# A change to a kernel

A Trainium2 kernel in raw Bass. Each change is traced through the code before it is run; then its result is given, and at the end why.

## The inputs

From the reference program:

~~~python
D_MODEL = 1024
BATCH = 1
SEQ = 256
DEPTH = 2
HEAD_DIM = 64
BRANCH_WIDTH = D_MODEL // 2
MIX_WIDTH = 2 * BRANCH_WIDTH
IN_WIDTH = 4 * MIX_WIDTH
N_HEADS_A = BRANCH_WIDTH // (2 * HEAD_DIM)
N_HEADS_B = BRANCH_WIDTH // HEAD_DIM
N_HEADS_C = BRANCH_WIDTH // HEAD_DIM
N_HEADS_D = BRANCH_WIDTH // HEAD_DIM
DIL_PAIRS = ((128, 1), (512, 4), (2048, 16))
MOBA_BLOCK = 256
MOBA_TOPK = 3
MOBA_CHUNK = 32
Q_BLOCK = 128
N_EVEN = (DEPTH + 1) // 2
N_ODD = DEPTH // 2
EPS = 1e-6
NEG_INF = -1e30
kernel_name = 'hybrid_diff_dilated_moba_stickbreak'
_drawn_inputs = setup_inputs
def setup_inputs(seed: int = 0) -> dict:
    key = jax.random.key(seed)
    ks = jax.random.split(key, 15)
    f32 = jnp.float32
    def nrm(k, shape, sd):
        return jax.random.normal(k, shape, f32) * sd
    return {
        'x': nrm(ks[0], (BATCH, SEQ, D_MODEL), 1.0),
        'c': nrm(ks[1], (BATCH, D_MODEL), 1.0),
        'norm_w': 1.0 + nrm(ks[2], (DEPTH, D_MODEL), 0.02),
        'w_mod': nrm(ks[3], (DEPTH, D_MODEL, 3 * D_MODEL), 0.5 * D_MODEL ** -0.5),
        'b_mod': nrm(ks[4], (DEPTH, 3 * D_MODEL), 0.02),
        'w_in': nrm(ks[5], (DEPTH, D_MODEL, IN_WIDTH), D_MODEL ** -0.5),
        'w_out': nrm(ks[6], (DEPTH, MIX_WIDTH, D_MODEL), MIX_WIDTH ** -0.5),
        'a_q_norm': 1.0 + nrm(ks[7], (N_EVEN, HEAD_DIM), 0.02),
        'a_k_norm': 1.0 + nrm(ks[8], (N_EVEN, HEAD_DIM), 0.02),
        'a_lambda': nrm(ks[9], (N_EVEN, 4, HEAD_DIM), 0.1),
        'a_subln': 1.0 + nrm(ks[10], (N_EVEN, 2 * HEAD_DIM), 0.02),
        'b_q_norm': 1.0 + nrm(ks[11], (N_EVEN, HEAD_DIM), 0.02),
        'b_k_norm': 1.0 + nrm(ks[12], (N_EVEN, HEAD_DIM), 0.02),
        'c_q_norm': 1.0 + nrm(ks[13], (N_ODD, HEAD_DIM), 0.02),
        'c_k_norm': 1.0 + nrm(ks[14], (N_ODD, HEAD_DIM), 0.02),
    }
def setup_inputs(seed=0):
    import zlib
    import numpy as np
    out = dict(_drawn_inputs(seed))
    spreads = {}
    factors = {'norm_w': 8.0,
     'b_mod': 3.503,
     'a_q_norm': 8.0,
     'a_k_norm': 8.0,
     'a_lambda': 8.0,
     'a_subln': 8.0,
     'b_q_norm': 8.0,
     'b_k_norm': 8.0,
     'c_q_norm': 8.0,
     'c_k_norm': 8.0}
    for name, (base, spread) in spreads.items():
        noise = np.random.default_rng([zlib.crc32(name.encode()), seed]).standard_normal(out[name].shape)
        drawn = base * np.exp(spread * noise) if base else spread * noise
        out[name] = __import__('jax').numpy.asarray(drawn.astype(out[name].dtype))
    for name, factor in factors.items():
        out[name] = (out[name] * factor).astype(out[name].dtype)
    return out
~~~

## The kernel

This version passes the check below. Parts that the changes do not touch are left out, as marked.

~~~python
import math
from contextlib import ExitStack
import concourse.bass as bass
from concourse import mybir
F32 = mybir.dt.float32
F32R = mybir.dt.float32r
BF16 = mybir.dt.bfloat16
ALU = mybir.AluOpType
ACT = mybir.ActivationFunctionType
P = 128
D = 1024
S = 256
LAYERS = 2
KB = D // P
HD = 64
EPS = 1e-6
SCALE = HD ** -0.5
MASKED = 1e30
LAMBDA_INIT = 0.8 - 0.6 * math.exp(-0.3 * 0)
CHUNK = 512
UNIT = 256
KH = KB // 2
RAW = 6
PIECES = 3
AHEAD = 2
MAPW = 384
IN_UNITS = 16
UNITS = 20
SLOTS = 2 * UNITS
CHUNKS = UNITS // 2
ORDER = (1, 0, 2, 5, 4, 6, 3, 7)
K1, Q1, V1, K2, Q2, V2, G1, G2 = range(8)
FIRST_MAP = (11, 23)
FIRST_D = 21
TURN_LAG, PV_LAG = 2, 3
TRI_LAG, PV_LAG_D = 2, 3
GATE_AT = (26, 28, 30, 32)
SUBLN_AT = (24, 26)
MOD_AT = {(0, 2 + 3 * g // 2): divmod(g, 4) for g in range(24)}
MOD_AT.update({(1, 4 + 2 * g): divmod(24 + g, 4) for g in range(8)})
MOD_SUM_LAG = 2
MOD_SUM_AT = {(layer, h + MOD_SUM_LAG): i for (layer, h), (i, step) in MOD_AT.items() if step == 3}
MOD_PE = (3, 7)
R_C, R_NORM, R_BMOD = 0, KB, KB + LAYERS * KB
R_QK = R_BMOD + LAYERS * 3 * KB
R_SUBLN = R_QK + 6
ROWS = R_SUBLN + 1
C_ID, C_MEAN, C_HEAD, C_MEAN128, C_TRI, C_NEG = (P * i for i in range(6))
C_DIST, C_CAUSAL, C_DIL = (P * 6 + S * i for i in range(3))
C_LATE = 2 * P
CONSTS = P * 6 + S * 3
V_A, V_B, V_GATE = 0, 2 * KB, 4 * KB
V_QK = 6 * KB
V_SUBLN = V_QK + 6
V_CACT = V_SUBLN + 1
V_TMP = V_CACT + KB
V_LAM = V_TMP + 8
V_EPS = V_LAM + 8
V_N = V_EPS + 2
def work(h):
    if 0 <= h - 2 * IN_UNITS < 4:
        return IN_UNITS + h % 2, (h - 2 * IN_UNITS) // 2
    return h // 2, h % 2
def lo_first(layer, h):
    return h >= 2 * IN_UNITS or h % 2 == 1 and h < 24
def stored_at(h):
    return [h - 36] if 36 <= h < 39 else []
def done(n):
    return SLOTS * (n // UNITS) + next(h for h in range(SLOTS) if work(h) == (n % UNITS, 1)) + 1
def maps_at(layer, h, lag=0):
    out = []
    for m in range(16 if layer == 0 else 8):
        if h == FIRST_MAP[m // 8] + m % 8 + lag - (m == 15 and lag == PV_LAG):
            out.append(m)
    return out
def sticks_at(layer, h, lag=0):
    h -= lag
    return [h - FIRST_D] if layer == 1 and 0 <= h - FIRST_D < 8 else []
def head_of(layer, m):
    if layer == 0 and m < 8:
        return m // 2 if m % 2 else None
    return m - 4 if layer == 0 else 12 + m
def normed(layer, u):
    return u < IN_UNITS and u // 2 in ((K1, Q1, K2, Q2) if layer == 0 else (K1, Q1))
def norms():
    out = []
    for layer in range(LAYERS):
        out.append((layer, -1, "rms", 0))
        for h in range(SLOTS):
            if h % 2 and h >= 3 and normed(layer, (h - 3) // 2):
                out.append((layer, h, "unit", (h - 3) // 2))
            if layer == 0 and h in SUBLN_AT:
                out.append((layer, h, "subln", SUBLN_AT.index(h)))
    return out
NORMS = norms()
def norm_at(layer, h):
    return [(j, kind, i) for j, (la, hh, kind, i) in enumerate(NORMS) if (la, hh) == (layer, h)]
def freed_by_vector(n):
    u = n % UNITS
    return u // 2 in (G1, G2) or u >= IN_UNITS
def frees(n, vector):
    return sum(freed_by_vector(i) == vector for i in range(n + 1))
SQUARED = [sum(kind != "rms" for _, _, kind, _ in NORMS[:j + 1]) for j in range(len(NORMS))]
UNIT_NORMS = [j for j, (_, _, kind, _) in enumerate(NORMS) if kind == "unit"]
def turned_by(layer, m):
    return m // 2 + 1 if layer == 0 and m < 8 else (m - 3 if layer == 0 else 13 + m)
def slope(layer, m):
    if layer == 0 and m < 8:
        return 2.0 ** (-8.0 * (m // 2 + 1) / 4)
    return 2.0 ** (-(m % 8 + 1))
def program(nc, x, w_mod, w_in, w_out, a_lambda, vectors, consts, out):
    with ExitStack() as ctx:
        def sb(name, shape, dt=F32):
            return ctx.enter_context(nc.sbuf_tensor(name, shape, dt))
        def bank(name):
            return ctx.enter_context(nc.psum_tensor(name, [P, 512], F32))
        def sem(name):
            return ctx.enter_context(nc.semaphore(name))
        raw = sb("raw", [P, RAW, KH, CHUNK])
        w_hi = sb("w_hi", [P, PIECES, KH, UNIT], F32R)
        w_lo = sb("w_lo", [P, PIECES, KH, UNIT], F32R)
        h_hi = sb("h_hi", [P, KB, S], F32R)
        h_lo = sb("h_lo", [P, KB, S], F32R)
        y_hi = sb("y_hi", [P, KB, S], F32R)
        y_lo = sb("y_lo", [P, KB, S], F32R)
        xT = sb("xT", [P, KB, S])
        y = sb("y", [P, KB, S])
        gates = sb("gates", [P, KB, S])
        kT = sb("kT", [P, 2, 4, S])
        qZ = sb("qZ", [P, 2, 8, S])
        val = sb("val", [P, 2, 2, CHUNK])
        n_raw = sb("n_raw", [P, 2, 512])
        n_sq = sb("n_sq", [P, 512])
        part_hi = sb("part_hi", [P, 2 * MAPW], F32R)
# ... lines 135 to 159 left out
        out_tok = x_tok
        proj = [bank("proj0"), bank("proj1")]
        sumsq = bank("sumsq")
        score = [bank("score0"), bank("score1"), bank("turned")]
# ... lines 164 to 167 left out
        def bank_of(n):
            u = n % UNITS
            return sumsq if u == IN_UNITS + 1 else proj[u % 2 if u < IN_UNITS + 2 else u - IN_UNITS - 2]
        raw_full = [sem(f"raw_full{i}") for i in range(RAW)]
        w_first = sem("w_first")
        x_in, vec_in, lam_in = sem("x_in"), sem("vec_in"), sem("lam_in")
        cst_in, late_in = sem("cst_in"), sem("late_in")
        masks_ok = sem("masks_ok")
        exact_ok = sem("exact_ok")
        zeroed = sem("zeroed")
        cols_T, cols_ok = sem("cols_T"), sem("cols_ok")
        act_c = sem("act_c")
        vec_c = sem("vec_c")
        xT_T, xT_ok = sem("xT_T"), sem("xT_ok")
        mod_v = sem("mod_v")
        mod_pe = sem("mod_pe")
        mod_part = sem("mod_part")
        pool_step = sem("pool_step")
        mod_T = sem("mod_T")
        scale_ok = sem("scale_ok")
        mod_ok = sem("mod_ok")
        hi_done, lo_done = sem("hi_done"), sem("lo_done")
        half_done = sem("half_done")
        free_act, free_dve = sem("free_act"), sem("free_dve")
        xsq, xsum = sem("xsq"), sem("xsum")
        x_rms, x_normed = sem("x_rms"), sem("x_normed")
        h_pre, h_hi_ok, h_ok = sem("h_pre"), sem("h_hi_ok"), sem("h_ok")
        sq_full, sq_hi_ok, sq_ok = sem("sq_full"), sem("sq_hi_ok"), sem("sq_ok")
        ssq_ok = sem("ssq_ok")
        ln_ok, y0_ok, y0_sq = (sem(n) for n in ("ln_ok", "y0_ok", "y0_sq"))
        nt_ok, norm_ok = sem("nt_ok"), sem("norm_ok")
        g_step, ln_sigmoid = sem("g_step"), sem("ln_sigmoid")
        slope_ok, bias_ok = sem("slope_ok"), sem("bias_ok")
        score_ok, logit_ok, exp_ok, prob_ok = (sem(n) for n in ("score_ok", "logit_ok", "exp_ok", "prob_ok"))
        turn_ok, probsT_ok = sem("turn_ok"), sem("probsT_ok")
        pv_ok, y_raw = sem("pv_ok"), sem("y_raw")
        d_abs, d_exp, d_ln, d_sp = (sem(n) for n in ("d_abs", "d_exp", "d_ln", "d_sp"))
        sp_full_hi, sp_ok, d_tri, d_a = (sem(n) for n in ("sp_full_hi", "sp_ok", "d_tri", "d_a"))
        y_ok, y_hi_ok, y_lo_ok = sem("y_ok"), sem("y_hi_ok"), sem("y_lo_ok")
        out_T, out_ok, stored = sem("out_T"), sem("out_ok"), sem("stored")
        dve_step = sem("dve_step")
        chunks = [("mod_v", i) for i in range(4)] + [("w", 0)]
        needed = {("w", i): 4 * i - AHEAD for i in range(1, CHUNKS * LAYERS)}
        needed.update({("mod_g", i): SLOTS * layer + h for (layer, h), (i, step) in MOD_AT.items() if step == 0})
        chunks += sorted(needed, key=lambda key: (needed[key], key[0] != "w"))
        halves = [(kind, i, half) for kind, i in chunks for half in range(2)]
        place = {key: n for n, key in enumerate(halves)}
        def source(kind, i, half):
            if kind == "mod_v":
                w, col = w_mod[0], CHUNK * ((i + 2) % 4)
            elif kind == "mod_g":
                w, col = (w_mod[0], CHUNK * (4 + i)) if i < 2 else (w_mod[1], CHUNK * (i - 2))
            elif i % CHUNKS < IN_UNITS // 2:
                w, col = w_in[i // CHUNKS], CHUNK * ORDER[i % CHUNKS]
            else:
                w, col = w_out[i // CHUNKS], CHUNK * (i % CHUNKS - IN_UNITS // 2)
            return w[half * KH * P:(half + 1) * KH * P, col:col + CHUNK].rearrange("(k p) n -> p k n", p=P)
        def raw_block(kind, i, k):
            return raw[:, place[kind, i, k // KH] % RAW, k % KH, :]
        def raw_piece(piece):
            u, half = work(piece % SLOTS)
            chunk = CHUNKS * (piece // SLOTS) + u // 2
            return raw[:, place["w", chunk, half] % RAW, :, (u % 2) * UNIT:(u % 2 + 1) * UNIT]
        def wait_raw(eng, kind, i, half):
            n = place[kind, i, half]
            eng.wait_ge(raw_full[n % RAW], 16 * (n // RAW + 1))
        block = ctx.enter_context(nc.Block())
        @block.sync
        def _(sp):
            def load(n):
                if n >= RAW:
# ... lines 239 to 245 left out
                    else:
                        last = max(p for p in range(4) if work(4 * (j % CHUNKS) + p)[1] == half)
                        sp.wait_ge(lo_done, 4 * j + last + 1)
                to, whence = raw[:, n % RAW, :, :], source(*halves[n])
# ... lines 250 to 269 left out
        def _(act):
# ... lines 271 to 275 left out
            for i in range(4):
                act.wait_ge(xT_T, i + 1)
                nc.scalar.activation(xT[:, 2 * i:2 * i + 2, :], proj[i % 2][:, :], ACT.Copy).then_inc(xT_ok, 1)
            def split_hi(piece):
                if piece:
                    wait_raw(act, "w", piece // 4, work(piece % SLOTS)[1])
                else:
                    act.wait_ge(w_first, 16)
                if piece >= PIECES:
                    act.wait_ge(half_done, piece - PIECES + 1)
                nc.scalar.activation(w_hi[:, piece % PIECES, :, :], raw_piece(piece), ACT.Copy).then_inc(hi_done, 1)
            def norm_seed(j, width):
                act.wait_ge(ssq_ok, j + 1)
                if j:
                    act.wait_ge(norm_ok, j)
                nc.scalar.activation(n_y0[:, 0:width], sumsq[:, 0:width], ACT.Ln,
                                     bias=v[:, V_EPS:V_EPS + 1]).then_inc(ln_ok, 1)
                act.wait_ge(ln_ok, j + 1)
                nc.scalar.activation(n_y0[:, 0:width], n_y0[:, 0:width], ACT.Exp, scale=-0.5).then_inc(y0_ok, 1)
                act.wait_ge(y0_ok, j + 1)
                nc.scalar.activation(n_t[:, 0:width], n_y0[:, 0:width], ACT.Square).then_inc(y0_sq, 1)
            def take_unit(layer, u):
                n = UNITS * layer + u
                group, part = u // 2, u % 2
                b = proj[n % 2]
                act.wait_ge(half_done, done(n))
                if normed(layer, u):
                    r = UNIT_NORMS.index(norm_of[layer, u])
                    if r >= 2:
                        act.wait_ge(norm_ok, UNIT_NORMS[r - 2] + 1)
                    nc.scalar.activation(n_raw[:, r % 2, :], b[:, :], ACT.Copy).then_inc(free_act, 1)
                elif group in (V1, V2):
                    nc.scalar.activation(val[:, int(group == V2), :, part * UNIT:(part + 1) * UNIT],
                                         b[:, :].rearrange("p (t n) -> p t n", t=2), ACT.Copy).then_inc(free_act, 1)
                elif group == K2:
                    nc.scalar.activation(kT[:, 1, 2 * part:2 * part + 2, :],
                                         b[:, :].rearrange("p (a s) -> p a s", a=2), ACT.Copy).then_inc(free_act, 1)
                elif group == Q2:
                    act.wait_ge(zeroed, 4)
                    for odd in range(2):
                        half = slice(HD * odd, HD * odd + HD)
                        i = nc.scalar.activation(qZ[half, 1, 4 * part + odd:4 * part + 4:2, :],
                                                 b[half, :].rearrange("p (a s) -> p a s", a=2), ACT.Copy, scale=SCALE)
                    i.then_inc(free_act, 1)
                else:
                    i = 2 * (group - G1) + part
                    act.wait_ge(h_ok, KB * (layer + 1))
                    nc.scalar.activation(gates[:, 2 * i:2 * i + 2, :],
                                         b[:, :].rearrange("p (a s) -> p a s", a=2), ACT.Abs).then_inc(g_step, 1)
                    g, steps = gates[:, 2 * i:2 * i + 2, :], 4 * (4 * layer + i)
                    act.wait_ge(g_step, steps + 1)
                    nc.scalar.activation(g, g, ACT.Exp, scale=-1.0).then_inc(g_step, 1)
                    act.wait_ge(g_step, steps + 2)
                    nc.scalar.activation(g, g, ACT.Ln, bias=1.0).then_inc(g_step, 1)
            def take_gates(layer, i):
                g = gates[:, 2 * i:2 * i + 2, :]
                act.wait_ge(ln_sigmoid, 4 * layer + i + 1)
                nc.scalar.activation(g, g, ACT.Exp).then_inc(g_step, 1)
            def square_x(layer, i):
                if layer:
                    act.wait_ge(free_dve, frees(UNITS * layer - 4 + i, True))
                    act.wait_ge(y_ok, 4 * layer)
                else:
                    act.wait_ge(xT_ok, i + 1)
                nc.scalar.activation(gates[:, 2 * i:2 * i + 2, :], xT[:, 2 * i:2 * i + 2, :], ACT.Square).then_inc(xsq, 1)
            def square_hi(layer, j, kind, i):
                if j > 1:
                    act.wait_ge(ssq_ok, j)
                if kind == "unit":
                    act.wait_ge(free_act, frees(UNITS * layer + i, False))
                    src = n_raw[:, UNIT_NORMS.index(j) % 2, :]
                else:
                    act.wait_ge(y_raw, 2 * i + 2)
                    src = y[:, 2 * i:2 * i + 2, :].rearrange("p a s -> p (a s)")
                nc.scalar.activation(sq_hi, src, ACT.Square).then_inc(sq_hi_ok, 1)
            def store_x(i):
                act.wait_ge(out_T, i + 1)
                act.wait_ge(y_lo_ok, 4 * LAYERS)
                nc.scalar.activation(out_tok[:, :, i * UNIT:(i + 1) * UNIT],
                                     final[i][:, :].rearrange("p (t f) -> p t f", t=2), ACT.Copy).then_inc(out_ok, 1)
            norm_of = {(la, i): j for j, (la, _, kind, i) in enumerate(NORMS) if kind == "unit"}
            for layer in range(LAYERS):
                for i in range(4) if layer == 0 else (3,):
                    square_x(layer, i)
                norm_seed(norm_at(layer, -1)[0][0], S)
                for k in range(KB):
# ... lines 362 to 364 left out
                    act.wait_ge(mod_ok, 1)
                    nc.scalar.activation(h_hi[:, k, :], gates[:, k, :], ACT.Identity,
                                         bias=v[:, V_B + KB * layer + k:V_B + KB * layer + k + 1]).then_inc(h_hi_ok, 1)
                for h in range(SLOTS):
                    if SLOTS * layer + h + AHEAD < SLOTS * LAYERS:
                        split_hi(SLOTS * layer + h + AHEAD)
                    for j, kind, i in norm_at(layer, h + 1):
                        square_hi(layer, j, kind, i)
                    if h % 2 and h < 2 * IN_UNITS:
                        take_unit(layer, h // 2)
                    if h % 2 == 0 and 2 * G1 < h // 2 <= IN_UNITS:
                        take_gates(layer, h // 2 - 1 - 2 * G1)
                    if layer == 0 and h == 1:
                        act.wait_ge(late_in, 16)
                        nc.scalar.activation(exact[:, :, :], cst[:, C_HEAD:C_NEG + P].rearrange("p (a b) -> p a b", a=4),
                                             ACT.Copy).then_inc(exact_ok, 1)
                    for j, _, _ in norm_at(layer, h):
                        norm_seed(j, 512)
                    for m in maps_at(layer, h, TURN_LAG):
                        t = head_of(layer, m)
                        if t is not None:
                            act.wait_ge(turn_ok, t + 1)
                            if t >= 2:
                                act.wait_ge(pv_ok, t - 1)
                            nc.scalar.activation(probsT[:, t % 2, 0:MAPW], turned[:, 0:MAPW], ACT.Copy).then_inc(probsT_ok, 1)
                    for m in maps_at(layer, h, PV_LAG):
                        t = head_of(layer, m)
                        if t is not None and (layer == 0 and m < 8 or m % 2):
                            blk = m // 2
                            act.wait_ge(pv_ok, t + 1)
                            nc.scalar.activation(y[:, blk, :], mixed[:, 0:S], ACT.Copy).then_inc(y_raw, 1)
                    for m in sticks_at(layer, h, TRI_LAG):
                        act.wait_ge(d_tri, m + 1)
                        act.wait_ge(pv_ok, 20 + m - 1)
                        nc.scalar.activation(probsT[:, m % 2, 0:MAPW], score[m % 3][:, 0:MAPW], ACT.Exp).then_inc(d_a, 1)
                    for m in sticks_at(layer, h, PV_LAG_D):
                        if m % 2:
                            act.wait_ge(pv_ok, 20 + m + 1)
                            nc.scalar.activation(y[:, 4 + m // 2, :], mixed[:, 0:S], ACT.Copy).then_inc(y_raw, 1)
                    for m in maps_at(layer, h):
                        M = 16 * layer + m
# ... lines 406 to 425 left out
                    if h in GATE_AT:
                        i = GATE_AT.index(h)
                        act.wait_ge(y_ok, 4 * layer + i + 1)
                        nc.scalar.activation(y_hi[:, 2 * i:2 * i + 2, :], y[:, 2 * i:2 * i + 2, :], ACT.Copy).then_inc(y_hi_ok, 1)
                    if layer == LAYERS - 1:
                        for i in stored_at(h):
# ... lines 432 to 434 left out
        def _(dve):
            steps = [0]
            def link(ins):
                steps[0] += 1
                ins.then_inc(dve_step, 1)
                dve.wait_ge(dve_step, steps[0])
            def col(i, n=1):
                return v[:, i:i + n]
# ... lines 443 to 457 left out
            link(nc.vector.reciprocal(col(V_CACT, KB), col(V_CACT, KB)))
            nc.vector.tensor_tensor(col(V_CACT, KB), col(V_CACT, KB), cols[:, R_C:R_C + KB], ALU.mult).then_inc(vec_c, 1)
            dve.wait_ge(act_c, 2)
            nc.vector.scalar_tensor_tensor(out=col(V_LAM + 4), in0=col(V_LAM + 3), scalar=-LAMBDA_INIT,
# ... lines 462 to 466 left out
            def take_scale(layer, sums):
                b = R_BMOD + 3 * KB * layer
                nw = R_NORM + KB * layer
                link(nc.vector.tensor_tensor(col(V_TMP, KB), sums, cols[:, b + KB:b + 2 * KB], ALU.add))
                link(nc.vector.scalar_tensor_tensor(out=col(V_TMP, KB), in0=col(V_TMP, KB), scalar=1.0,
                                                    in1=cols[:, nw:nw + KB], op0=ALU.add, op1=ALU.mult))
                return nc.vector.tensor_scalar_mul(col(V_A + KB * layer, KB), col(V_TMP, KB), -0.5)
            def take_shift(layer, sums):
                b = R_BMOD + 3 * KB * layer
                return nc.vector.tensor_tensor(col(V_B + KB * layer, KB), sums, cols[:, b:b + KB], ALU.add)
            def take_gate(layer):
                o = 32 * layer + 2 * KB
                b = R_BMOD + 3 * KB * layer + 2 * KB
                return nc.vector.tensor_tensor(col(V_GATE + KB * layer, KB), small[:, o:o + KB],
                                               cols[:, b:b + KB], ALU.add)
            def split_lo(piece):
                dve.wait_ge(hi_done, piece + 1)
                nc.vector.tensor_tensor(w_lo[:, piece % PIECES, :, :], raw_piece(piece),
                                        w_hi[:, piece % PIECES, :, :], ALU.subtract).then_inc(lo_done, 1)
            def refine(j, width, signal=None):
                dve.wait_ge(y0_sq, j + 1)
                nc.vector.scalar_tensor_tensor(out=n_t[:, 0:width], in0=sumsq[:, 0:width], scalar=EPS,
                                               in1=n_t[:, 0:width], op0=ALU.add, op1=ALU.mult).then_inc(nt_ok, 1)
                dve.wait_ge(nt_ok, j + 1)
                i = nc.vector.scalar_tensor_tensor(out=n_t[:, 0:width], in0=n_t[:, 0:width], scalar=-3.0,
                                                   in1=n_y0[:, 0:width], op0=ALU.add, op1=ALU.mult)
                if signal is None:
                    link(i)
                else:
                    i.then_inc(signal, 1)
# ... lines 497 to 525 left out
            def norm_unit(j, layer, u):
                refine(j, 512)
                r = UNIT_NORMS.index(j)
                grp, part = u // 6, u % 2
                is_k = u // 2 in (K1, K2)
                w = V_QK + 4 * layer + 2 * grp + is_k
                if is_k:
                    i = nc.vector.scalar_tensor_tensor(
                        out=kT[:, grp, 2 * part:2 * part + 2, :],
                        in0=n_raw[:, r % 2, :].rearrange("p (a s) -> p a s", a=2), scalar=col(w),
                        in1=n_t[:, :].rearrange("p (a s) -> p a s", a=2), op0=ALU.mult, op1=ALU.mult)
                else:
                    dve.wait_ge(zeroed, 4)
                    for odd in range(2):
                        half = slice(HD * odd, HD * odd + HD)
                        i = nc.vector.scalar_tensor_tensor(
                            out=qZ[half, grp, 4 * part + odd:4 * part + 4:2, :],
                            in0=n_raw[half, r % 2, :].rearrange("p (a s) -> p a s", a=2), scalar=v[half, w:w + 1],
                            in1=n_t[half, :].rearrange("p (a s) -> p a s", a=2), op0=ALU.mult, op1=ALU.mult)
                i.then_inc(norm_ok, 1)
            def norm_subln(j, i):
                refine(j, 512)
                nc.vector.scalar_tensor_tensor(
                    out=y[:, 2 * i:2 * i + 2, :], in0=y[:, 2 * i:2 * i + 2, :], scalar=col(V_SUBLN),
                    in1=n_t[:, :].rearrange("p (a s) -> p a s", a=2), op0=ALU.mult, op1=ALU.mult).then_inc(norm_ok, 1)
            for layer in range(LAYERS):
                if layer:
                    refine(norm_at(layer, -1)[0][0], S)
                for k in range(KB + 1):
                    if layer == 0 and k == KH:
                        split_lo(1)
                    if layer and k < KB:
                        nc.vector.scalar_tensor_tensor(
                            out=gates[:, k, :], in0=xT[:, k, :], scalar=col(V_A + KB * layer + k),
                            in1=n_t[:, 0:S], op0=ALU.mult, op1=ALU.mult).then_inc(h_pre, 1)
                    if k:
                        dve.wait_ge(h_hi_ok, KB * layer + k)
                        nc.vector.scalar_tensor_tensor(
                            out=h_lo[:, k - 1, :], in0=gates[:, k - 1, :], scalar=col(V_B + KB * layer + k - 1),
                            in1=h_hi[:, k - 1, :], op0=ALU.add, op1=ALU.subtract).then_inc(h_ok, 1)
                dve.wait_ge(h_ok, KB * (layer + 1))
                nc.vector.tensor_copy(col(V_TMP), col(V_EPS)).then_inc(norm_ok, 1)
                if layer:
                    nc.vector.tensor_scalar_mul(mask_id[:, :], ident, MASKED)
                    nc.vector.tensor_copy(mask_tri[:, :], tri).then_inc(masks_ok, 1)
                for h in range(SLOTS):
                    u = h // 2
                    n = UNITS * layer + u
                    for j, kind, i in norm_at(layer, h - 1) if h else []:
                        if kind == "unit":
                            norm_unit(j, layer, i)
                        else:
                            norm_subln(j, i)
                    if lo_first(layer, h) and SLOTS * layer + h + AHEAD < SLOTS * LAYERS:
                        split_lo(SLOTS * layer + h + AHEAD)
                    if h % 2 == 0 and 2 * G1 < u <= IN_UNITS:
                        i = u - 1 - 2 * G1
                        g = gates[:, 2 * i:2 * i + 2, :]
                        dve.wait_ge(g_step, 4 * (4 * layer + i) + 4)
                        nc.vector.tensor_tensor(g, proj[(n - 1) % 2][:, :].rearrange("p (a s) -> p a s", a=2), g,
                                                ALU.mult).then_inc(free_dve, 1)
                        dve.wait_ge(free_dve, frees(n - 1, True))
                    if h >= 2 * IN_UNITS and work(h)[1]:
                        i = work(h)[0] - IN_UNITS
                        dve.wait_ge(half_done, SLOTS * layer + h + 1)
                        for fb in range(2):
                            k = 2 * i + fb
                            s = nc.vector.scalar_tensor_tensor(
                                out=xT[:, k, :], in0=bank_of(UNITS * layer + IN_UNITS + i)[:, fb * S:(fb + 1) * S],
                                scalar=col(V_GATE + KB * layer + k), in1=xT[:, k, :], op0=ALU.mult, op1=ALU.add)
                        s.then_inc(free_dve, 1)
                    for m in maps_at(layer, h):
                        M = 16 * layer + m
                        dve.wait_ge(score_ok, M + 1)
                        dve.wait_ge(bias_ok, M + 1)
                        if M >= 2:
                            dve.wait_ge(exp_ok, M - 1)
                        for tile, (cs, bs) in enumerate(((slice(0, P), slice(P, S)), (slice(P, MAPW), slice(0, S)))):
                            i = nc.vector.tensor_tensor_reduce(
                                out=logits[:, M % 2, cs], in0=score[M % 2][:, cs], in1=bias[:, M % 2, bs],
                                scale=1.0, scalar=3e38, op0=ALU.add, op1=ALU.min,
                                accum_out=stat[:, M % 2, tile:tile + 1])
                        i.then_inc(logit_ok, 1)
                    if h in GATE_AT:
                        i = GATE_AT.index(h)
                        ys = y[:, 2 * i:2 * i + 2, :]
                        dve.wait_ge(y_raw, 8 * layer + 2 * i + 2)
                        nc.vector.tensor_tensor(ys, ys, gates[:, 2 * i:2 * i + 2, :], ALU.mult).then_inc(y_ok, 1)
                    if not lo_first(layer, h) and SLOTS * layer + h + AHEAD < SLOTS * LAYERS:
                        split_lo(SLOTS * layer + h + AHEAD)
                    if h % 2 and u < IN_UNITS and u // 2 in (G1, G2):
                        i = u - 2 * G1
                        g = gates[:, 2 * i:2 * i + 2, :]
                        dve.wait_ge(g_step, 4 * (4 * layer + i) + 3)
                        nc.vector.scalar_tensor_tensor(
                            out=g, in0=proj[n % 2][:, :].rearrange("p (a s) -> p a s", a=2), scalar=0.0, in1=g,
                            op0=ALU.min, op1=ALU.subtract).then_inc(ln_sigmoid, 1)
                    if (layer, h) in MOD_AT:
                        i, step = MOD_AT[layer, h]
                        k = KH * (step // 2) + 2 + step % 2
                        w = raw_block("mod_g", i, k)
                        if step % 2 == 0:
                            wait_raw(dve, "mod_g", i, step // 2)
                        if step == 0:
                            if i:
                                dve.wait_ge(pool_step, 9 * i)
                            j = nc.vector.tensor_scalar_mul(acc_v[:, :], w, col(V_CACT + k))
                        else:
                            j = nc.vector.scalar_tensor_tensor(out=acc_v[:, :], in0=w, scalar=col(V_CACT + k),
                                                               in1=acc_v[:, :], op0=ALU.mult, op1=ALU.add)
                        if step % 2 == 0:
                            link(j)
                        else:
                            j.then_inc(mod_part, 1)
                            dve.wait_ge(mod_part, 2 * i + 1 + step // 2)
                    for m in maps_at(layer, h):
                        M = 16 * layer + m
                        dve.wait_ge(exp_ok, M + 1)
                        st = stat[:, M % 2, :]
                        link(nc.vector.reciprocal(st[:, 4:6], st[:, 2:4]))
                        for tile, cs in enumerate((slice(0, P), slice(P, MAPW))):
                            if layer == 0 and m < 8 and m % 2:
                                if tile == 0:
                                    link(nc.vector.tensor_scalar_mul(st[:, 6:8], st[:, 4:6], col(V_LAM + 4)))
                                i = nc.vector.scalar_tensor_tensor(
                                    out=probs[:, M % 3, cs], in0=probs[:, M % 3, cs], scalar=st[:, 6 + tile:7 + tile],
                                    in1=probs[:, (M - 1) % 3, cs], op0=ALU.mult, op1=ALU.add)
                            else:
                                i = nc.vector.tensor_scalar_mul(probs[:, M % 3, cs], probs[:, M % 3, cs],
# ... lines 655 to 657 left out
                    for m in sticks_at(layer, h):
# ... lines 659 to 663 left out
                        nc.vector.scalar_tensor_tensor(
                            out=probs[:, m % 3, 0:MAPW], in0=score[m % 3][:, 0:MAPW], scalar=0.0,
                            in1=logits[:, m % 2, 0:MAPW], op0=ALU.max, op1=ALU.add).then_inc(d_sp, 1)
                    if h in GATE_AT:
                        i = GATE_AT.index(h)
                        dve.wait_ge(y_hi_ok, 4 * layer + i + 1)
                        nc.vector.tensor_tensor(y_lo[:, 2 * i:2 * i + 2, :], y[:, 2 * i:2 * i + 2, :],
# ... lines 671 to 681 left out
        def _(pool):
# ... lines 683 to 686 left out
            def square(layer, h):
                for j, kind, i in norm_at(layer, h):
                    if kind == "unit":
                        pool.wait_ge(free_act, frees(UNITS * layer + i, False))
                        src = n_raw[:, UNIT_NORMS.index(j) % 2, :]
                    else:
                        pool.wait_ge(y_raw, 2 * i + 2)
                        src = y[:, 2 * i:2 * i + 2, :].rearrange("p a s -> p (a s)")
                    nc.gpsimd.tensor_tensor(n_sq[:, :], src, src, ALU.mult).then_inc(sq_full, 1)
                    pool.wait_ge(sq_full, SQUARED[j])
                    pool.wait_ge(sq_hi_ok, SQUARED[j])
                    nc.gpsimd.tensor_tensor(sq_lo, n_sq[:, :], sq_hi, ALU.subtract).then_inc(sq_ok, 1)
                    pool.wait_ge(sq_ok, SQUARED[j])
            def split_softplus(m):
                pool.wait_ge(d_sp, m + 1)
                if m >= 2:
                    pool.wait_ge(d_tri, m - 1)
                else:
                    pool.wait_ge(ssq_ok, len(NORMS))
                sp = probs[:, m % 3, 0:MAPW]
                nc.gpsimd.tensor_copy(sp_hi[m % 2], sp).then_inc(sp_full_hi, 1)
                pool.wait_ge(sp_full_hi, m + 1)
                nc.gpsimd.tensor_tensor(sp_lo[m % 2], sp, sp_hi[m % 2], ALU.subtract).then_inc(sp_ok, 1)
            def make_bias(layer, m):
                M = 16 * layer + m
                if M >= 2:
                    pool.wait_ge(logit_ok, M - 1)
                mask = dilated if layer == 0 and m >= 8 else causal
                nc.gpsimd.tensor_scalar(bias[:, M % 2, :], dist, slope(layer, m), 0.0, ALU.mult, ALU.add).then_inc(slope_ok, 1)
                pool.wait_ge(slope_ok, M + 1)
                nc.gpsimd.tensor_tensor(bias[:, M % 2, :], bias[:, M % 2, :], mask, ALU.add).then_inc(bias_ok, 1)
# ... lines 718 to 720 left out
            for k in range(KB):
                nc.gpsimd.tensor_tensor(gates[:, k, :], xT[:, k, :], n_t[:, 0:S], ALU.mult).then_inc(x_normed, 1)
            pool.wait_ge(scale_ok, 1)
            for k in range(KB):
                pool.wait_ge(x_normed, k + 1)
                nc.gpsimd.tensor_scalar(gates[:, k, :], gates[:, k, :], v[:, V_A + k:V_A + k + 1], 0.0,
                                        ALU.mult, ALU.add).then_inc(h_pre, 1)
            pool.wait_ge(late_in, 16)
            for layer in range(LAYERS):
                for h in range(SLOTS):
# ... lines 731 to 733 left out
                    if (layer, h) in MOD_AT:
# ... lines 735 to 741 left out
                        if step == 0:
                            pool.wait_ge(mod_T, 3 + i)
                            nc.gpsimd.tensor_scalar(acc, w, scalar, 0.0, ALU.mult, ALU.add).then_inc(pool_step, 2)
                            pool.wait_ge(pool_step, 9 * i + 2)
                        else:
                            nc.gpsimd.tensor_scalar(w, w, scalar, 0.0, ALU.mult, ALU.add).then_inc(pool_step, 1)
                            pool.wait_ge(pool_step, 9 * i + 2 * step + 1)
                            nc.gpsimd.tensor_tensor(acc, acc, w, ALU.add).then_inc(pool_step, 1)
# ... lines 750 to 755 left out
                if layer < LAYERS - 1:
                    pool.wait_ge(mod_T, 5 + 4)
                    for k in range(1, KB - 2):
                        pool.wait_ge(xsq, 4 * (layer + 1) + k // 2 + 1)
                        so_far = gates[:, 0, :] if k == 1 else x_sum
                        nc.gpsimd.tensor_tensor(x_sum, so_far, gates[:, k, :], ALU.add).then_inc(xsum, 1)
                        pool.wait_ge(xsum, k)
                    pool.wait_ge(ssq_ok, norm_at(layer + 1, -1)[0][0] + 1)
        @block.tensor
        def _(pe):
            def mm(o, a, b, start, stop):
                return nc.tensor.matmul(o, a, b, start=start, stop=stop, skip_group_check=True)
            def mm3(o, a_hi, a_lo, b_hi, b_lo, start, stop):
                mm(o, a_hi, b_hi, start, False)
                mm(o, a_hi, b_lo, False, False)
                return mm(o, a_lo, b_hi, False, stop)
            def mod_columns(acc, sums, start=True):
                for f in range(4):
                    s = mm(sums[:, f:f + 1], acc[:, f * P:(f + 1) * P], v[:, V_EPS + 1:V_EPS + 2], start, True)
                s.then_inc(mod_T, 1)
            def x_mean_squares(layer):
                if layer:
                    pe.wait_ge(nt_ok, norm_at(layer, -1)[0][0])
                    pe.wait_ge(free_dve, frees(UNITS * layer - 3, True))
                    pe.wait_ge(xsum, KB - 3)
                    mm(sumsq[:, 0:S], mean, x_sum, True, False)
                for k in range(KB - 2 if layer else 0, KB):
                    if k % 2 == 0:
                        pe.wait_ge(xsq, 4 * layer + k // 2 + 1)
                    s = mm(sumsq[:, 0:S], mean, gates[:, k, :], k == 0, k == KB - 1)
                s.then_inc(ssq_ok, 1)
# ... lines 787 to 815 left out
            def mean_squares(j, kind):
                pe.wait_ge(exact_ok, 1)
                if j:
                    pe.wait_ge(nt_ok, j)
                pe.wait_ge(sq_ok, SQUARED[j])
                ones = head_mean_r if kind == "unit" else mean128_r
                mm(sumsq[:, :], ones, sq_hi, True, False)
                mm(sumsq[:, :], ones, sq_lo, False, True).then_inc(ssq_ok, 1)
            def turn(layer, m, t):
                M = 16 * layer + m
                pe.wait_ge(prob_ok, M + 1)
                if t:
                    pe.wait_ge(probsT_ok, t)
                for b in range(3):
                    s = nc.tensor.transpose(turned[:, b * P:(b + 1) * P], probs[:, M % 3, b * P:(b + 1) * P], ident)
                s.then_inc(turn_ok, 1)
            def mix(layer, m, t):
                grp, wide = m // 8, layer == 0 and m < 8
                hh = m % 8
                if wide:
                    o, f = mixed[:, :], slice(P * (hh // 2), P * (hh // 2) + P)
                else:
                    o, f = mixed[HD * (hh % 2):HD * (hh % 2) + HD, :], slice(HD * hh, HD * hh + HD)
                if wide or m % 2 == 0:
                    pe.wait_ge(y_raw, 8 * layer + m // 2)
                mm(o[:, 0:S], val[:, grp, 0, f], probsT[:, t % 2, 0:S], True, False)
                mm(o[:, P:S], val[:, grp, 1, f], probsT[:, t % 2, S:MAPW], False, True).then_inc(pv_ok, 1)
            def scores(layer, m):
                M = 16 * layer + m
                grp, hh = m // 8, m % 8
                if m % 8 == 0:
                    pe.wait_ge(norm_ok, max(j for j in UNIT_NORMS if NORMS[j][0] == layer and NORMS[j][3] // 6 == grp) + 1)
                if M >= 2:
                    pe.wait_ge(logit_ok, M - 1)
                q, k = qZ[:, grp, hh, :], kT[:, grp, hh // 2, :]
                mm(score[M % 2][:, 0:P], q[:, 0:P], k[:, 0:P], True, True)
                mm(score[M % 2][:, P:MAPW], q[:, P:S], k[:, 0:S], True, True).then_inc(score_ok, 1)
            def stick_logits(m):
                if m == 0:
                    pe.wait_ge(free_act, frees(UNITS + 2 * Q2 + 1, False))
                    pe.wait_ge(masks_ok, 1)
                    pe.wait_ge(logit_ok, 24)
# ... lines 858 to 863 left out
                mm(score[m % 3][:, 0:P], mask_id[:, :], mask_tri[:, :], False, False)
                mm(score[m % 3][:, S:MAPW], mask_id[:, :], mask_tri[:, :], False, False).then_inc(score_ok, 1)
            def stick_sums(m):
                pe.wait_ge(sp_ok, m + 1)
                for part in (sp_hi[m % 2], sp_lo[m % 2]):
                    mm(score[m % 3][:, 0:MAPW], tri_r, part, False, False)
                    s = mm(score[m % 3][:, P:S], neg_r, part[:, S:MAPW], False, part is sp_lo[m % 2])
                s.then_inc(d_tri, 1)
            def project(layer, h):
# ... lines 873 to 877 left out
                if half == 0 and u == IN_UNITS + 1:
                    pe.wait_ge(nt_ok, sum(la <= layer for la, _, _, _ in NORMS))
                elif half == 0 and n >= 2:
                    was = IN_UNITS - 1 + UNITS * layer if u == IN_UNITS + 3 else n - 2
                    if freed_by_vector(was):
                        pe.wait_ge(free_dve, frees(was, True))
                    else:
                        pe.wait_ge(free_act, frees(was, False))
                parts = ((0, 1), (2, 3)) if u in (0, IN_UNITS, IN_UNITS + 1) else ((0, 1, 2, 3),)
                for kks in parts:
# ... lines 888 to 904 left out
            def attend(layer, h):
# ... lines 906 to 911 left out
                for m in maps_at(layer, h, PV_LAG):
                    t = head_of(layer, m)
                    if t is not None:
                        pe.wait_ge(probsT_ok, t + 1)
                        if m % 8 == (1 if layer == 0 and m < 8 else 0):
                            pe.wait_ge(free_act, frees(UNITS * layer + 2 * (V1 if m < 8 else V2) + 1, False))
                        mix(layer, m, t)
                for m in sticks_at(layer, h, TRI_LAG):
                    stick_sums(m)
                for m in sticks_at(layer, h, PV_LAG_D):
                    pe.wait_ge(d_a, m + 1)
                    if m == 0:
                        pe.wait_ge(free_act, frees(UNITS + 2 * V2 + 1, False))
                    mix(1, 8 + m, 20 + m)
                for m in maps_at(layer, h):
# ... lines 927 to 935 left out
            def turn_x(i):
                pe.wait_ge(free_dve, frees(UNITS * LAYERS - 4 + i, True))
                for t in range(2):
                    for f in range(2):
                        s = nc.tensor.transpose(final[i][:, (2 * t + f) * P:(2 * t + f + 1) * P],
                                                xT[:, 2 * i + f, t * P:(t + 1) * P], ident)
                s.then_inc(out_T, 1)
# ... lines 943 to 956 left out
def constants():
    import numpy as np
    p, col = np.arange(P)[:, None], np.arange(S)[None, :]
    d = P + p - col
    count = sum(((d % dil == 0) & (d <= window)).astype(int) for window, dil in ((128, 1), (512, 4), (2048, 16)))
    inside = (d >= 0) & (count > 0)
    f = np.arange(P)[None, :]
    parts = [p == f, np.full((P, P), 1.0 / D), (p // HD == f // HD) / HD, np.full((P, P), 1.0 / P),
             -1.0 * (p >= f), np.full((P, P), -1.0),
             d, np.where(d >= 0, 0.0, MASKED), np.where(inside, -np.log(np.maximum(count, 1)), MASKED)]
    return np.concatenate([np.asarray(a, np.float32) for a in parts], axis=1)
def small_vectors(inputs):
    import numpy as np
    rows = [np.reshape(inputs[name], (-1, P)) for name in ("c", "norm_w", "b_mod")]
    rows += [np.concatenate([inputs[f"{g}_{qk}_norm"]] * 2, axis=1) for g in "abc" for qk in "qk"]
    rows += [inputs["a_subln"]]
    used = np.concatenate(rows, axis=0)
    return np.concatenate([used, np.zeros((P - len(used), P), used.dtype)], axis=0)
def kernel(**inputs):
# ... lines 976 to 982 left out
    args = [nc.dram_tensor(name, a.shape, mybir.dt.from_np(a.dtype), kind="ExternalInput").ap()
            for name, a in arrays.items()]
    out = nc.dram_tensor("out_x", (1, S, D), F32, kind="ExternalOutput").ap()
# ... lines 986 to 988 left out
~~~

## The check

Each version is built for the chip and then run in the instruction-level simulator with its race detector on. The run must end, and the outputs must be finite and agree with the reference within bounds. A version can fail by a data race, a semaphore race, a deadlock, NaN or inf, wrong values, a read of memory that it has not written, or a refusal by the build. The simulator fills memory that was never written with NaN and refuses most reads of bytes that still belong to an earlier tile. The race detector takes semaphore waits and drains, with what follows from them, as order. Queue order serves between TensorE's matmuls and transposes, except in the row-tile case below; on another engine it does not order a compute instruction's write after an earlier compute instruction's read, whatever the distance. It also counts as data races, when nothing orders them, two engines on one PSUM bank and 32-partition quadrant, reads included; two matmuls from different row tiles of one tiling mode into one bank and quadrant; and two Pool instructions in which different Q7 cores both read or both write the same 16 partitions, the cores being counted from each operand's start partition. A wait on an engine's compute instruction covers its earlier compute instructions. Most reads of SBUF or PSUM bytes last written under another tensor's name are refused, padding included.

## Change 1, to the kernel above

~~~diff
--- before.py
+++ after.py
@@ -34,7 +34,7 @@
 FIRST_D = 21
 TURN_LAG, PV_LAG = 2, 3
 TRI_LAG, PV_LAG_D = 2, 3
-GATE_AT = (26, 28, 30, 32)
+GATE_AT = (27, 29, 31, 33)
 SUBLN_AT = (24, 26)
 MOD_AT = {(0, 2 + 3 * g // 2): divmod(g, 4) for g in range(24)}
 MOD_AT.update({(1, 4 + 2 * g): divmod(24 + g, 4) for g in range(8)})
@@ -96,8 +96,7 @@
 def norm_at(layer, h):
     return [(j, kind, i) for j, (la, hh, kind, i) in enumerate(NORMS) if (la, hh) == (layer, h)]
 def freed_by_vector(n):
-    u = n % UNITS
-    return u // 2 in (G1, G2) or u >= IN_UNITS
+    return n % UNITS >= IN_UNITS
 def frees(n, vector):
     return sum(freed_by_vector(i) == vector for i in range(n + 1))
 SQUARED = [sum(kind != "rms" for _, _, kind, _ in NORMS[:j + 1]) for j in range(len(NORMS))]
@@ -196,7 +195,8 @@
         ssq_ok = sem("ssq_ok")
         ln_ok, y0_ok, y0_sq = (sem(n) for n in ("ln_ok", "y0_ok", "y0_sq"))
         nt_ok, norm_ok = sem("nt_ok"), sem("norm_ok")
-        g_step, ln_sigmoid = sem("g_step"), sem("ln_sigmoid")
+        g_step = sem("g_step")
+        ln_sigmoid, silu_ok = sem("ln_sigmoid"), sem("silu_ok")
         slope_ok, bias_ok = sem("slope_ok"), sem("bias_ok")
         score_ok, logit_ok, exp_ok, prob_ok = (sem(n) for n in ("score_ok", "logit_ok", "exp_ok", "prob_ok"))
         turn_ok, probsT_ok = sem("turn_ok"), sem("probsT_ok")
@@ -303,6 +303,8 @@
                     r = UNIT_NORMS.index(norm_of[layer, u])
                     if r >= 2:
                         act.wait_ge(norm_ok, UNIT_NORMS[r - 2] + 1)
+                    if layer:
+                        act.wait_ge(silu_ok, 4 * layer)
                     nc.scalar.activation(n_raw[:, r % 2, :], b[:, :], ACT.Copy).then_inc(free_act, 1)
                 elif group in (V1, V2):
                     nc.scalar.activation(val[:, int(group == V2), :, part * UNIT:(part + 1) * UNIT],
@@ -320,8 +322,13 @@
                 else:
                     i = 2 * (group - G1) + part
                     act.wait_ge(h_ok, KB * (layer + 1))
+                    if i < 2:
+                        act.wait_ge(norm_ok, max(j for j in UNIT_NORMS if NORMS[j][0] == layer) + 1)
+                    else:
+                        act.wait_ge(silu_ok, 4 * layer + i - 1)
                     nc.scalar.activation(gates[:, 2 * i:2 * i + 2, :],
                                          b[:, :].rearrange("p (a s) -> p a s", a=2), ACT.Abs).then_inc(g_step, 1)
+                    nc.scalar.activation(n_raw[:, i % 2, :], b[:, :], ACT.Copy).then_inc(free_act, 1)
                     g, steps = gates[:, 2 * i:2 * i + 2, :], 4 * (4 * layer + i)
                     act.wait_ge(g_step, steps + 1)
                     nc.scalar.activation(g, g, ACT.Exp, scale=-1.0).then_inc(g_step, 1)
@@ -578,13 +585,6 @@
                             norm_subln(j, i)
                     if lo_first(layer, h) and SLOTS * layer + h + AHEAD < SLOTS * LAYERS:
                         split_lo(SLOTS * layer + h + AHEAD)
-                    if h % 2 == 0 and 2 * G1 < u <= IN_UNITS:
-                        i = u - 1 - 2 * G1
-                        g = gates[:, 2 * i:2 * i + 2, :]
-                        dve.wait_ge(g_step, 4 * (4 * layer + i) + 4)
-                        nc.vector.tensor_tensor(g, proj[(n - 1) % 2][:, :].rearrange("p (a s) -> p a s", a=2), g,
-                                                ALU.mult).then_inc(free_dve, 1)
-                        dve.wait_ge(free_dve, frees(n - 1, True))
                     if h >= 2 * IN_UNITS and work(h)[1]:
                         i = work(h)[0] - IN_UNITS
                         dve.wait_ge(half_done, SLOTS * layer + h + 1)
@@ -610,6 +610,7 @@
                         i = GATE_AT.index(h)
                         ys = y[:, 2 * i:2 * i + 2, :]
                         dve.wait_ge(y_raw, 8 * layer + 2 * i + 2)
+                        dve.wait_ge(silu_ok, 4 * layer + i + 1)
                         nc.vector.tensor_tensor(ys, ys, gates[:, 2 * i:2 * i + 2, :], ALU.mult).then_inc(y_ok, 1)
                     if not lo_first(layer, h) and SLOTS * layer + h + AHEAD < SLOTS * LAYERS:
                         split_lo(SLOTS * layer + h + AHEAD)
@@ -617,9 +618,16 @@
                         i = u - 2 * G1
                         g = gates[:, 2 * i:2 * i + 2, :]
                         dve.wait_ge(g_step, 4 * (4 * layer + i) + 3)
+                        dve.wait_ge(free_act, frees(n, False))
                         nc.vector.scalar_tensor_tensor(
-                            out=g, in0=proj[n % 2][:, :].rearrange("p (a s) -> p a s", a=2), scalar=0.0, in1=g,
+                            out=g, in0=n_raw[:, i % 2, :].rearrange("p (a s) -> p a s", a=2), scalar=0.0, in1=g,
                             op0=ALU.min, op1=ALU.subtract).then_inc(ln_sigmoid, 1)
+                    if h % 2 == 0 and 2 * G1 < u <= IN_UNITS:
+                        i = u - 1 - 2 * G1
+                        g = gates[:, 2 * i:2 * i + 2, :]
+                        dve.wait_ge(g_step, 4 * (4 * layer + i) + 4)
+                        nc.vector.tensor_tensor(g, n_raw[:, i % 2, :].rearrange("p (a s) -> p a s", a=2), g,
+                                                ALU.mult).then_inc(silu_ok, 1)
                     if (layer, h) in MOD_AT:
                         i, step = MOD_AT[layer, h]
                         k = KH * (step // 2) + 2 + step % 2
~~~

### Trace

1. The hunks, in order.
- `GATE_AT` moves from (26, 28, 30, 32) to (27, 29, 31, 33). It places the DVE gate product, `y_lo`, and the ACT `y_hi`.
- `freed_by_vector` keeps only units 16 to 19. Every `frees` value changes, so waits on `free_act` and `free_dve` change.
- A semaphore `silu_ok` is new.
- `take_unit`, normed branch: a layer 1 wait `silu_ok >= 4` before the write of `n_raw`.
- `take_unit`, gate branch: new waits, and a Copy of the bank into `n_raw[:, i % 2, :]` that increments `free_act`.
- DVE: the old SiLU product and its `free_dve` wait are removed.
- DVE gate product: a new wait on `silu_ok`.
- DVE log-sigmoid: reads `n_raw` instead of PSUM and waits on `free_act`. The SiLU product reappears later in the slot, reads `n_raw`, and increments `silu_ok`.

2. Slot times. Gate units are u = 12 to 15. ACT `take_unit` runs at h = 25, 27, 29, 31 (i = 0 to 3), `take_gates` at h = 26, 28, 30, 32. DVE log-sigmoid runs at 25, 27, 29, 31, SiLU at 26, 28, 30, 32, and the gate product at 27, 29, 31, 33. Each gate product follows its own SiLU by one slot.

3. Does `free_act` count right? Per layer each of units 0 to 15 increments once: the layer 1 Q2 branch increments only after its loop, and each gate unit now once at the Copy. `frees(15, False)` = 16, `frees(20, False)` = 17. Layer 1 unit 0 is indeed the 17th increment. The waits in `square_hi`, Pool `square` and `stick_logits` use the same function, so `frees(UNITS + 2 * Q2 + 1, False)` = 16 + 10 = 26 names unit 9 of layer 1. These counts agree.

4. Does `free_dve` count right? The remaining increments come from output units, at DVE h = 34, 35, 37, 39 (units 16, 17, 18, 19). `frees(17, True)` = 2, `frees(19, True)` = 4, `frees(36, True)` = 5. `square_x(1, 3)` waits 4, `x_mean_squares(1)` waits 2, which is the release of `sumsq` by unit 17; `turn_x(0)` waits 5. All can be met and name the right increment.

5. PSUM release. In `project`, unit 14 waits on unit 12, unit 16 on 14, and unit 19 on `was` = 15. All three now take the `free_act` arm. The bank has two ACT readers, Abs then Copy; the increment is on the later one, and a wait on it covers Abs. DVE no longer reads these banks. Unit 18 waits `frees(16, True)` = 1, its bank being `proj[0]`, last held by unit 16. Parts of `project` are left out, but this release logic is printed. For a bank in `final`, `turn_x` waits on DVE; DVE had waited `free_act` for unit 15 at h = 31 and `y_raw` for the last `y` Copy at h = 33, so the ACT reads are carried by those waits. No bank is open.

6. Who last used `n_raw` before the layer 0 gate Copy? `NORMS` has j = 0 rms, 1 to 8 units, 9 and 10 subln, 11 rms, 12 to 15 units. For i = 0 and 1 the wait is `norm_ok >= 9` in layer 0, `>= 16` in layer 1. `norm_ok` receives one increment per norm, the rms one from the `tensor_copy`. Norm 8 completes at DVE h = 22, before ACT h = 25. Its chain runs back through `y0_sq`, `ssq_ok`, `sq_ok` and `sq_hi_ok`, so Pool's product and subtract and ACT's own `square_hi` read are ordered too. This access closes.

7. Reuse within the gates. i = 2 waits `silu_ok >= 4 * layer + 1`, that is SiLU 0, which is the last reader of `n_raw[:, 0]`; the log-sigmoid before it on DVE is covered. i = 3 waits for SiLU 1. In layer 1 the first normed copy waits `silu_ok >= 4`, after the SiLU of h = 32. Layer 1 i = 2 waits 5. No old read remains open, nor does an ACT write over an ACT write, since DVE waited on the earlier Copy.

8. Is the value ready? Log-sigmoid waits `g_step` 4i + 3 (Ln) and `frees(n, False)`, 13 for i = 0, the Copy. SiLU later waits the fourth `g_step`, from the Exp that itself waited on `ln_sigmoid`. It reads the same buffer, not overwritten until i + 2. The Copy between Abs and Exp adds no `g_step`, so the counts of four per gate hold. The arithmetic is unchanged: min(x, 0) minus ln(1 + exp(-|x|)), then exp, times x.

9. Removing `dve.wait_ge(free_dve, frees(n - 1, True))` also removed an order on DVE itself. The Trainium skill warns that DRAIN does not make a same-engine read after a write safe. Does the gate product still see `norm_subln`'s `y`? Subln 0 is at DVE h = 25 and SiLU 0 at h = 26; gate 0 at h = 27 waits `silu_ok >= 1`, which covers both. Subln 1 is at h = 27, SiLU 1 at 28, gate 1 at 29 with `silu_ok >= 2`. Gate 3 waits 4. The in-place `gates` write is covered by the same wait. Had the gate stayed at 28 for i = 1, the SiLU would come later in that slot; the shift to 29 is what makes the wait meetable.

10. Other DVE work that could have leaned on that wait: `stat` writes are separated by `link` at each map; `logits` by `exp_ok`; `n_t` by the seed, which waits `norm_ok`. Stick updates begin at h = 21 and wrap the three-deep `probs` at h = 24, before the first removed wait, so that wait was not what protected the wrap.

11. Deadlock. ACT h = 29 waits for SiLU 0 of DVE h = 26, which needs ACT h = 26 `take_gates`. DVE SiLU at h = 28 follows logits and `split_lo(30)`, which need `split_hi(30)` at ACT h = 28, before `take_gates`. The exp wait comes after SiLU. ACT at h = 27 ends by waiting `y_ok` from DVE's gate, which sits before DVE's exp wait and needs only earlier `y_raw` and SiLU 0.

12. The latest gate, h = 33: DVE first runs `split_lo(35)`, needing ACT `split_hi(35)`, which needs `half_done >= 33`, PE h = 32. That is unit 16 half 0, blocks 0 to 3 from gates 0 and 1 (h = 27, 29). Gates 2 and 3 feed half 1, at h = 34. The operand waits in `project` are left out; the data needed is available in that order. `y_raw` reaches 8 at ACT h = 32, so the gate's wait is met.

13. `gates` in the next layer: `square_x` waits `y_ok >= 4 * layer`, all gate products done, before writing; `h_ok` still precedes Abs. The smaller `free_dve` count removes no order here.

14. Operands. `n_raw[:, i % 2, :]` is [128, 512] FP32, rearranged to 2 by 256, matching `g`. Both SBUF inputs start at partition 0, so the Trainium skill's different-quadrant hang does not apply. One semaphore is added and no tensor.

15. No fault stands. The riskiest new access is the gate Copy into `n_raw`, closed by `norm_ok` for i below 2, by `silu_ok` for later i, and by `silu_ok >= 4` on re-entry in layer 1. The risk left is in unseen lines of `project` and in aliases. The forecast is a pass.

Verdict before the run: it passes the check (chance of passing: 88 in 100).

### Result

The version passed the check.

## Why change 1 passed

A near version deadlocked:

~~~text
DeadlockException: Deadlock detected!
simulate(): machine quiescent with 11 timeline(s) still parked — deadlock:
  Core 0: DVE waits for an instruction of its own.
  Core 0: DVE is stuck at I-1659 (TensorTensor, kernel.py:614): silu_ok (Sem151) is 2 and must be >= 3. DVE I-1661 (TensorTensor, kernel.py:619) would add 1, but comes 1 instruction after this wait, on the same engine; 5 more instructions would add to it.
  Core 0: SP is stuck at I-148 (EventSemaphore, just before kernel.py:254): pool_step (Sem124) is 44 and must be >= 45. PL I-2304 (TensorTensor, kernel.py:761) would add 1, but PL is stuck at it; 24 more instructions would add to it.
[cut]
~~~

From that version to this one:

~~~diff
--- before.py
+++ after.py
@@ -35,5 +35,5 @@
 TURN_LAG, PV_LAG = 2, 3
 TRI_LAG, PV_LAG_D = 2, 3
-GATE_AT = (28, 29, 30, 32)
+GATE_AT = (27, 29, 31, 33)
 SUBLN_AT = (24, 26)
 MOD_AT = {(0, 2 + 3 * g // 2): divmod(g, 4) for g in range(24)}
@@ -613,10 +613,4 @@
                         dve.wait_ge(silu_ok, 4 * layer + i + 1)
                         nc.vector.tensor_tensor(ys, ys, gates[:, 2 * i:2 * i + 2, :], ALU.mult).then_inc(y_ok, 1)
-                    if h % 2 == 0 and 2 * G1 < u <= IN_UNITS:
-                        i = u - 1 - 2 * G1
-                        g = gates[:, 2 * i:2 * i + 2, :]
-                        dve.wait_ge(g_step, 4 * (4 * layer + i) + 4)
-                        nc.vector.tensor_tensor(g, n_raw[:, i % 2, :].rearrange("p (a s) -> p a s", a=2), g,
-                                                ALU.mult).then_inc(silu_ok, 1)
                     if not lo_first(layer, h) and SLOTS * layer + h + AHEAD < SLOTS * LAYERS:
                         split_lo(SLOTS * layer + h + AHEAD)
@@ -629,4 +623,10 @@
                             out=g, in0=n_raw[:, i % 2, :].rearrange("p (a s) -> p a s", a=2), scalar=0.0, in1=g,
                             op0=ALU.min, op1=ALU.subtract).then_inc(ln_sigmoid, 1)
+                    if h % 2 == 0 and 2 * G1 < u <= IN_UNITS:
+                        i = u - 1 - 2 * G1
+                        g = gates[:, 2 * i:2 * i + 2, :]
+                        dve.wait_ge(g_step, 4 * (4 * layer + i) + 4)
+                        nc.vector.tensor_tensor(g, n_raw[:, i % 2, :].rearrange("p (a s) -> p a s", a=2), g,
+                                                ALU.mult).then_inc(silu_ok, 1)
                     if (layer, h) in MOD_AT:
                         i, step = MOD_AT[layer, h]
~~~

The place most easily broken is the order of two DVE blocks in one slot. The gate product waits `dve.wait_ge(silu_ok, 4 * layer + i + 1)`, and the SiLU product that increments `silu_ok` stands later in the same slot body, at h = 26, 28, 30 and 32 for i = 0 to 3. A gate in the slot of its own SiLU therefore waits for a later instruction on its own queue. `GATE_AT = (27, 29, 31, 33)` puts every gate one slot after its SiLU.

In the near version `GATE_AT` was (28, 29, 30, 32). Gates 0 and 1 found counts 1 and 2. Gate 2, at h = 30, needed 3 while SiLU 2 stood behind it. The message says this: `silu_ok` is 2 and must be >= 3, and I-1661 "comes 1 instruction after this wait, on the same engine". Gate 3, at 32, has the same order (not run). The SP and Pool stalls are likely downstream.

The rule is in-order issue on VectorE, which the Trainium skill states, and the message names the pair.

The reused `n_raw` holds too: `norm_ok` at least 9 or 16 protects i below 2, and `silu_ok` protects the later copies.

On a chip. No chip run of this version is shown, and a pass in the simulator leaves that open.

The trace in hindsight. The forecast was right. Steps 2 and 9 decided it: each gate follows its SiLU by one slot, and step 9 even noted that a gate i = 1 at 28 would meet its SiLU "later in that slot", the order that stopped the near version for i = 2 at 30. Step 15 ranked the `n_raw` copy as riskiest instead, and its closing lines do hold. Step 1 overstates one thing without harm: not every `frees` value changes, since for n below 12 both counts stay as they were. 

Step 5 rests on the unprinted alias behind `final`, and step 12 on the left-out operand waits of `project`. The pass settles both doubts in the simulator only.

To carry over. When a wait is added between two blocks of one in-order queue, list the loop slot and the position in the body of the wait and of its increment for every index, since one index in the shared slot with the increment behind the wait is enough to deadlock.
